# A change to a kernel

A Trainium2 kernel in raw Bass. Each change is traced through the code before it is run; then its result is given, and at the end why.

## The inputs

From the reference program:

~~~python
D_MODEL = 1024
BATCH = 1
SEQ = 512
DEPTH = 1
DEC_BATCH = 8
DEC_SEQ = 4
PAST_LEN = 4096
PAGE_SIZE = 128
N_BRANCH = 4
BRANCH_W = D_MODEL // N_BRANCH
GDN_H = 4
GDN_DK = 64
GDN_DV = BRANCH_W // GDN_H
HG_H = 4
HG_DK = 64
HG_DV = BRANCH_W // HG_H
SSD_H = 8
SSD_P = BRANCH_W // SSD_H
SSD_N = 64
SSD_G = 2
ML_H = 4
ML_DK = 64
ML_DV = BRANCH_W // ML_H
CONV_K = 4
CHUNK = 64
D_FF = -(-8 * D_MODEL // (3 * 256)) * 256
EPS = 1e-6
NEG = -1e30
GDN_CONV_W = 2 * GDN_H * GDN_DK + GDN_H * GDN_DV
SSD_CONV_W = SSD_H * SSD_P + 2 * SSD_G * SSD_N
IN_SPLITS = (GDN_CONV_W, GDN_H * GDN_DV, GDN_H, GDN_H,
             HG_H * HG_DK, HG_H * HG_DK, HG_H * HG_DV, HG_H * HG_DV,
             SSD_H * SSD_P, SSD_CONV_W, SSD_H,
             ML_H * ML_DK, ML_H * ML_DK, ML_H * ML_DV, ML_H * ML_DV, ML_H, ML_H,
             N_BRANCH * D_MODEL)
kernel_name = 'hybrid_gdn_hgrn2_ssd_mlstm_step'
~~~

The reference program's inputs, by name, type and shape:

~~~text
x_prompt: float32 [1, 512, 1024]
x_sample: float32 [8, 4, 1024]
c_prompt: float32 [1, 1024]
c_sample: float32 [8, 1024]
state_gdn: float32 [1, 8, 4, 64, 64]
state_gdn_conv: float32 [1, 8, 3, 768]
state_hgrn: float32 [1, 8, 4, 64, 64]
state_ssd: float32 [1, 8, 8, 64, 32]
state_ssd_conv: float32 [1, 8, 3, 512]
state_mlstm_c: float32 [1, 8, 4, 64, 64]
state_mlstm_n: float32 [1, 8, 4, 64]
state_mlstm_m: float32 [1, 8, 4]
ada_w: float32 [1, 1024, 6144]
ada_b: float32 [1, 6144]
norm1_w: float32 [1, 1024]
norm2_w: float32 [1, 1024]
w_in: float32 [1, 1024, 7960]
gdn_conv_w: float32 [1, 4, 768]
gdn_conv_b: float32 [1, 768]
gdn_a_log: float32 [1, 4]
gdn_dt_bias: float32 [1, 4]
gdn_norm_w: float32 [1, 64]
hg_lb_logits: float32 [1, 256]
hg_norm_w: float32 [1, 64]
ssd_conv_w: float32 [1, 4, 512]
ssd_conv_b: float32 [1, 512]
ssd_a_log: float32 [1, 8]
ssd_dt_bias: float32 [1, 8]
ssd_d: float32 [1, 8]
ssd_norm_w: float32 [1, 256]
ml_b_i: float32 [1, 4]
ml_b_f: float32 [1, 4]
ml_norm_w: float32 [1, 64]
w_branch: float32 [1, 4, 256, 1024]
w_out: float32 [1, 1024, 1024]
ffn_w_in: float32 [1, 1024, 5632]
ffn_w_out: float32 [1, 2816, 1024]
final_norm_w: float32 [1024]
~~~

## The kernel

This version passes the check below. Parts that the changes do not touch are left out, as marked.

~~~python
from contextlib import ExitStack
import numpy as np
import concourse.bass as bass
from concourse import mybir
F32 = mybir.dt.float32
F32R = mybir.dt.float32r
U32 = mybir.dt.uint32
ALU = mybir.AluOpType
ACT = mybir.ActivationFunctionType
AX = mybir.AxisListType
P = 128
# ... lines 12 to 18 stand in the diff
HN = TA // 2
NT = T // P
FF = 2816
KF = FF // P
# ... lines 23 to 25 left out
R = 4
SLOT = 2048
MIX_ORDER = [0, 1, 2, 9, 10, 4, 5, 6, 11, 12, 13]
EARLY = 2 * len(MIX_ORDER)
MIX_ORDER += [8, 14]
Z_ORDER = [3, 7]
GROUP_COLS = [0, 256, 512, 768, 1032, 1288, 1544, 1800, 2056, 2312, 2568, 2832, 3088, 3344, 3600]
C_GB, C_GA, C_DT, C_MI, C_MF, C_GATE = 1024, 1028, 2824, 3856, 3860, 3864
# ... lines 34 to 41 left out
ADA_ORDER = [0, 1, 4, 5, 2, 3, 6, 7]
# ... lines 43 to 45 left out
LAG = 8
PIECE = KF // 2 * P
# ... lines 48 to 54 stand in the diff
V_SN, V_GN, V_HN, V_MN, V_2 = 122, 124, 125, 126, 127
def host_constants():
# ... lines 57 to 76 left out
class Chain:
    def __init__(self, sem, stages):
        self.sem, self.stages = sem, stages
        self.at = {(t, name): n for n, (t, name, _) in enumerate(stages)}
    def begin(self, eng, t, name):
        n = self.at[(t, name)]
        if n:
            eng.wait_ge(self.sem, n)
    def after(self, eng, t, name):
        eng.wait_ge(self.sem, self.at[(t, name)] + 1)
# ... lines 87 to 168 left out
ADA_READ = {v: RESULT[(u, 1)] + 1 for u, (kind, v) in enumerate(SEQUENCE) if kind == "ada"}
# ... lines 170 to 210 left out
def shared_order(chains):
    free = {"pe": 0.0, "dve": 0.0, "act": 0.0}
    at = {c: 0 for c in chains}
    when = {}
    ready = {c: 0.0 for c in chains}
    out, unit, part_, evac = [], 0, 0, []
# ... lines 217 to 221 left out
    while unit < UNITS or any(at[c] < len(chains[c]) for c in chains):
# ... lines 223 to 238 left out
        late, freed = when.get(("s", NT, "s_statec")), when.get(("x", ADA_READ[6]))
        late = max(late, freed + LOADED) if late is not None and freed is not None else None
        if split < (EARLY if late is None else len(mix_tiles)):
            e, side = stage_ // 2, stage_ % 2
# ... lines 243 to 280 left out
        elif c == "x":
# ... lines 282 to 288 left out
            if part_ == PARTS[kind]:
                unit, part_ = unit + 1, 0
# ... lines 291 to 300 left out
def trunk(nc, A, O):
    ctx = ExitStack()
    with ctx:
        ctx.enter_context(nc.allow_non_contiguous_dma(reason="state vectors, a few KB"))
        def sb(name, shape):
            return ctx.enter_context(nc.sbuf_tensor(name, shape, F32))
        def sem(name):
            return ctx.enter_context(nc.semaphore(name))
        ps = ctx.enter_context(nc.psum_tensor("ps", [P, 8, 512], F32))
        cst = sb("cst", [P, K_N])
        vt = sb("vt", [P, V_2])
        mod = sb("mod", [P, 6 * KD, NB + 1])
        coef = sb("coef", [P, KD, NB + 1])
        rstd = sb("rstd", [P, TA])
        colp = sb("colp", [P, 4])
        hcol = sb("hcol", [P, 2, 6])
# ... lines 317 to 328 stand in the diff
        S_cn = sb("S_cn", [P, 2, 2, DK])
        S_c, S_n = S_cn[:, 0], S_cn[:, 1]
        Q_n = sb("Q_n", [P, 2, NB])
        eG = sb("eG", [P, 2, NB])
        eH = sb("eH", [P, 2, NB])
        eR = sb("eR", [P, 4, NB])
        twice = [("ring", [P, R, SLOT]),
# ... lines 336 to 347 stand in the diff
        ada_rows = part(4744, 2048)
        cT = part(C0 - 256, KD * 32).rearrange("p (k b) -> p k b", b=32)
        xT0 = part(0, KD * TA).rearrange("p (k n) -> p k n", n=TA)
        xT = xT0
# ... lines 352 to 375 left out
        h_lo = hT_parts[:, :, :]
        w_hi, w_lo = ([scr_parts[:, B0 + (2 * e + q) * PIECE:B0 + (2 * e + q + 1) * PIECE] for e in range(2)] for q in range(2))
        def mix_weights(i, e):
            n, c = load_of[("mixer", i // 2)], i % 2
            return (b[:, n % R, :].rearrange("p (k c) -> p k c", k=KD)[:, 4 * e:4 * e + 4, c * P:(c + 1) * P] for b in (ring, ring_parts))
        last_tile = 2 * len(MIX_ORDER) - 1
        def mix_hi(i, e):
            b = wx_hi[:, e, :] if i % 2 == 0 or i == last_tile else pj_parts[:, MO + e, 0:512]
# ... lines 384 to 390 stand in the diff
        rms = [[Er[:, :], Vr[:, :]]] + [[pj[:, f, :], pj[:, f + 1, :]] for f in (0, 2, 8)]
        gates = [pj[:, f, :] for f in GBUF] + [Er[:, :], Vr[:, :]]
        def piece(m):
# ... lines 394 to 399 left out
            if m < M_FFA:
                n, e = first["wout"] + (m - M_WOUT) // 2, m % 2
                return n, ring[:, n % R, :].rearrange("p (k c) -> p k c", k=KD)[:, :, e * P:(e + 1) * P]
            if m < M_FFB:
                n, e = first["ffa"] + (m - M_FFA) // 2, m % 2
                return n, ring[:, n % R, :].rearrange("p (k e c) -> p k e c", k=KD, e=2)[:, :, e, :]
# ... lines 406 to 413 stand in the diff
        ones = cst[:, K_ONE:K_ONE + P]
        def neg(t):
# ... lines 416 to 418 left out
        d_cst, d_vec, d_x, d_c, d_wsm, d_row, d_hist, d_st = (sem(n) for n in
            ("d_cst", "d_vec", "d_x", "d_c", "d_wsm", "d_row", "d_hist", "d_st"))
        d_q = {n: sem(f"d_q_{n}") for n in ("gdn", "hgrn", "ssd", "mlstm")}
        d_wb = [sem("d_wb0"), sem("d_wb1")]
        d_xout, d_xin = sem("d_xout"), sem("d_xin")
        d_tail_g, d_tail_s = sem("d_tail_g"), sem("d_tail_s")
        w_split_hi, w_split = sem("w_split_hi"), sem("w_split")
        w_done = sem("w_done")
        gate_read = sem("gate_read")
        act_hi, act_split = sem("act_hi"), sem("act_split")
        normed = sem("normed")
        high_done = sem("high_done")
        z_ready, rows_out = sem("z_ready"), sem("rows_out")
        q_out = {n: sem(f"q_out_{n}") for n in ("ssd", "gdn", "hgrn", "mlstm")}
        x_split_hi, x_split, x_half = sem("x_split_hi"), sem("x_split"), sem("x_half")
        h_split_hi, h_split = sem("h_split_hi"), sem("h_split")
        rms_ready, branch_ready = sem("rms_ready"), sem("branch_ready")
        merged = sem("merged")
        squared = sem("squared")
        y_ready, y_done, y_act, y_dve = (sem(n) for n in ("y_ready", "y_done", "y_act", "y_dve"))
        w_in_slot = [sem(f"w_in_slot{n}") for n in range(R)]
        w_used = sem("w_used")
        d_ada = [sem(f"d_ada{n}") for n in range(4)]
        x_turned, x_copied, x_squared, x_summed, turned = (sem(n) for n in ("x_turned", "x_copied", "x_squared", "x_summed", "turned"))
        zeroed, c_clear = sem("zeroed"), sem("c_clear")
# ... lines 444 to 449 stand in the diff
        pre = Chain(pre_s, [(0, n, e) for n, e in pre])
# ... lines 451 to 454 left out
        order = shared_order({"g": gdn.stages, "h": hgrn.stages, "s": rest.stages})
# ... lines 456 to 462 stand in the diff
        first, n = {}, 0
        for kind, count in phases:
            first[kind] = n
            n += count
        counts = dict(phases)
        window, last_unit, load_of = [("ada1", n) for n in range(4)], {}, {}
        for u, (kind, v) in enumerate(SEQUENCE):
# ... lines 470 to 474 left out
            if kind == "ada":
                for e in range(2):
# ... lines 477 to 489 stand in the diff
            sp.dma_start(xstok(pj), A["x_sample"].rearrange("b t d -> (b t) d")).then_inc(d_x, 16)
# ... lines 491 to 495 left out
            def load(kind, slot, idx):
                full = ring[:, slot, :]
                if kind in ("ada1", "ada2", "mixer", "z", "wout"):
                    src = kp({"ada1": "ada_w", "ada2": "ada_w", "mixer": "w_in", "z": "w_in", "wout": "w_out"}[kind])
                    if kind in ("mixer", "z"):
                        c0 = GROUP_COLS[(MIX_ORDER if kind == "mixer" else Z_ORDER)[idx]]
                    else:
                        c0 = {"ada1": ADA_ORDER[idx % 8] * 256, "ada2": 2048 + idx * 256}.get(kind, idx * 256)
                    dst = full.rearrange("p (k c) -> p k c", k=KD)
                    for h in range(2):
                        sp.dma_start(dst[:, 4 * h:4 * h + 4, :], src[:, 4 * h:4 * h + 4, bass.ds(c0, 256)]).then_inc(w_in_slot[slot], 16)
                elif kind == "gate":
                    dst = full.rearrange("p (k e c) -> p k e c", k=KD, e=2)
                    for e in range(2):
                        c0 = C_GATE + (2 * (idx % 2) + e) * D + idx // 2 * P
                        sp.dma_start(dst[:, :, e, :], kp("w_in")[:, :, c0:c0 + P]).then_inc(w_in_slot[slot], 16)
                elif kind == "ffa":
                    dst = full.rearrange("p (k e c) -> p k e c", k=KD, e=2)
                    for e in range(2):
                        sp.dma_start(dst[:, :, e, :], kp("ffn_w_in")[:, :, bass.ds(idx * P + e * FF, P)]).then_inc(w_in_slot[slot], 16)
                else:
                    dst = full[:, 0:11 * P].rearrange("p (k c) -> p k c", c=P)
                    e, d = idx
                    for k0, k1 in ((0, 6), (6, 11)):
                        sp.dma_start(dst[:, k0:k1, :], kp("ffn_w_out")[:, 11 * e + k0:11 * e + k1, bass.ds(d * P, P)]).then_inc(w_in_slot[slot], 16)
# ... lines 521 to 534 left out
            def slot_of(kind, idx):
                return (first[kind] + idx) % R
# ... lines 537 to 553 left out
            for at, c0, w in ((R_G, C_GA, 4), (R_S, C_DT, 8), (R_M, C_MF, 4), (R_B, C_GB, 4), (R_I, C_MI, 4)):
                sp.dma_start(wsm[:, :, at:at + w], kp("w_in")[:, :, c0:c0 + w]).then_inc(d_wsm, 16)
            for at, name, c in ((R_G, "gdn_dt_bias", 0), (R_S, "ssd_dt_bias", 0), (R_M, "ml_b_f", 0),
                                (R_G, "gdn_a_log", 1), (R_S, "ssd_a_log", 1), (R_M, "ml_b_i", 2)):
# ... lines 558 to 563 stand in the diff
                stored_at[0] += 16
            def heads(dst, S):
# ... lines 566 to 646 left out
            for idx in range(R):
                sp.wait_ge(w_split, M_GATE + 2 * (counts["gate"] - R + idx) + 2)
                load("wout", slot_of("wout", idx), idx)
                if idx % 2 == 0:
                    lift_weights(6 + idx // 2)
# ... lines 652 to 671 stand in the diff
                yt = ytok(pj, t)
                store(O[0][0, t * P:(t + 1) * P, :] if t < NT else O[1].rearrange("b t d -> (b t) d"), yt)
            sp.wait_ge(stored, stored_at[0])
# ... lines 675 to 679 left out
        def _(pool):
# ... lines 681 to 696 left out
        def _(pe):
# ... lines 698 to 756 left out
            def three(out, wh, wl, hi, lo, start, stop):
                mm(out, wh, hi, start, False)
                mm(out, wl, hi, False, False)
                return mm(out, wh, lo, False, stop)
# ... lines 761 to 1162 left out
            def rest_pe():
# ... lines 1164 to 1171 left out
                for n in range(3):
                    rest.begin(pe, PRE, f"s_rcol{n}")
                    for t in range(2 * n, min(2 * n + 2, NT + 1)):
                        c0, w = t * P, (P if t < NT else NS)
# ... lines 1176 to 1322 left out
            def product(m, bank, hi, lo, start=True, stop=True, at=None, tiles_split=None, tiles=act_split):
                pe.wait_ge(w_split, (m if at is None else at) + 1)
                wh, wl = parts(m)
                n = len(hi)
                for k in range(n):
                    if tiles_split is not None:
                        pe.wait_ge(tiles, tiles_split + k + 1)
                    for h in range(2):
                        c = slice(h * HN, (h + 1) * HN)
                        o = ps[:, bank + h, 0:HN]
                        mm(o, wh[:, k, :], hi[k][:, c], start and k == 0, False)
                        mm(o, wl[:, k, :], hi[k][:, c], False, False)
                        last = mm(o, wh[:, k, :], lo[k][:, c], False, stop and k == n - 1)
                last.then_inc(w_done, 1)
            h_parts = [h_hi[:, k, :] for k in range(KD)], [h_lo[:, k, :] for k in range(KD)]
            for k in range(M_WOUT + LAG):
# ... lines 1339 to 1349 left out
                if k >= M_GATE + LAG:
# ... lines 1351 to 1356 left out
                    if j >= 2:
                        pe.wait_ge(lin_read, j - 1)
# ... lines 1359 to 1363 left out
            pe.drain().then_inc(mid_s, 1)
            mid.begin(pe, 0, "ss2")
            for j in range(KD):
                if j >= 2:
                    pe.wait_ge(tile_read, tiles_before["wout"] + j - 1)
                product(M_WOUT + j, 2 * (j % 2), m_hi, m_lo, tiles_split=0 if j == 0 else None)
# ... lines 1370 to 1385 stand in the diff
                for e in range(2):
                    wh, wl = parts(M_FFA + e)
                    for h in range(2):
                        c = slice(h * HN, (h + 1) * HN)
                        last = three(ps[:, 4 * e + h, 0:HN], wh[:, k, :], wl[:, k, :], h_hi[:, k, c], h_lo[:, k, c], k == 0, k == KD - 1)
# ... lines 1391 to 1400 stand in the diff
                for e in range(2):
                    c = slice(11 * e, 11 * e + 11)
# ... lines 1403 to 1409 stand in the diff
            sum_squares(0, 1)
            def turn(t, bank, k0=0):
# ... lines 1412 to 1419 left out
            pe.drain().then_inc(mid_s, 1)
            pe.wait_ge(tile_read, tiles_before["ffb"] + KD)
# ... lines 1422 to 1433 left out
        def _(act):
# ... lines 1435 to 1456 left out
            two = lambda b: b.rearrange("p (h n) -> p h n", h=2)
            def weights_high(i, e):
                raw, _ = mix_weights(i, e)
# ... lines 1460 to 1482 left out
            def read_group(g):
# ... lines 1484 to 1493 left out
                else:
                    c0 = 16 + 4 * v
# ... lines 1496 to 1566 left out
            def rest_act():
# ... lines 1568 to 1589 left out
                for n, f in enumerate(CONV_S):
                    rest.begin(act, PRE, f"s_silu{n}")
                    act.activation(pj[:, f, :], s_acc[:, 544 * (n % 2):544 * (n % 2 + 1)], ACT.Silu).then_inc(rest_s, 1)
# ... lines 1593 to 1600 left out
            for chain, t, name, engine in order:
# ... lines 1602 to 1605 left out
                elif engine == "act":
                    next(gens[chain])
# ... lines 1608 to 1615 stand in the diff
            high(0)
            hgrn.after(act, PAIRS[-1], "h_outc1")
            high(1)
            def z_out(m):
                act.wait_ge(w_done, m + 1)
                act.wait_ge(q_out[("gdn", "hgrn")[m // 2]], 64)
                act.activation(two(pj[:, Z_TILES[m], :]), ps[:, 2 * (m % 2):2 * (m % 2) + 2, 0:HN], ACT.Copy).then_inc(gate_read, 1)
            def gate_out(k):
                act.wait_ge(w_done, M_GATE + k + 1)
                if k >= len(gates):
                    act.wait_ge(lin_read, k - len(gates) + 1)
                act.activation(two(gates[k % len(gates)]), ps[:, 2 * (k % 2):2 * (k % 2) + 2, 0:HN], ACT.Sigmoid).then_inc(gate_read, 1)
            def merged_high(d):
                act.wait_ge(merged, d + 1)
                act.activation(m_hi[d], merged_t(pj, d), ACT.Copy).then_inc(act_hi, 1)
# ... lines 1631 to 1654 left out
            for z in (GZ, GZ + 1, HG, HG + 1):
                act.activation(pj[:, z, :], pj[:, z, :], ACT.Silu).then_inc(z_ready, 1)
# ... lines 1657 to 1667 left out
            act.wait_ge(lin_done, 4 * KD - 3)
            merged_high(6)
# ... lines 1670 to 1706 stand in the diff
                w = P if t < NT else NS
                act.wait_ge(y_done, t + 1)
                act.activation(ytok(pj, t)[:, 0:512], ps[0:w, Y_BANK[t], :], ACT.Identity, scale=coef[0:w, 0, t:t + 1]).then_inc(y_act, 1)
        @block.vector
        def _(dve):
            MUL, ADD, SUB = ALU.mult, ALU.add, ALU.subtract
# ... lines 1713 to 1728 left out
            def done(chain):
                dve.drain().then_inc(chain.sem, 1)
# ... lines 1731 to 1740 left out
            for d in range(KD):
                dve.wait_ge(x_copied, d + 1)
                dve.tensor_tensor(hT[:, d, :], xT0[:, d, :], xT0[:, d, :], MUL).then_inc(x_squared, 1)
            def ada_bias(c0, c1):
                return vt[:, V_ADAB + c0:V_ADAB + c1].unsqueeze(2).to_broadcast([P, c1 - c0, 9])
            def first_modulation(k0):
                for c in (k0, KD + k0):
                    tt(mod[:, c:c + 4, :], ps[:, 2 + k0 // 4, c * 9:(c + 4) * 9].rearrange("p (c b) -> p c b", b=9), ada_bias(c, c + 4), ADD)
                coefficients(V_N1, 0, k0, k0 + 4)
# ... lines 1750 to 1763 stand in the diff
                dve.wait_ge(x_split_hi, 2 * i + e + 1)
                dve.tensor_tensor(lo, raw, mix_hi(i, e).bitcast(F32), SUB).then_inc(x_split, 1)
# ... lines 1766 to 1769 left out
            for k0 in (0, 4):
# ... lines 1771 to 1776 left out
                dve.wait_ge(h_split_hi, tile_count(k0) - 1)
                dve.tensor_tensor(h_lo[:, k0:k0 + 4, T:TA], hT[:, k0:k0 + 4, T:TA], h_hi[:, k0:k0 + 4, T:TA].bitcast(F32), SUB).then_inc(h_split, 1)
# ... lines 1779 to 1803 left out
            two = lambda b: b.rearrange("p (h n) -> p h n", h=2)
# ... lines 1805 to 2049 left out
            def gdn_dve():
                yield from gdn_pre()
                for t in PAIRS:
# ... lines 2053 to 2076 left out
                    for q in range(2):
                        own = cols[:, t:t + 2, 0, T_G + q:T_G + 4:2].unsqueeze(3).to_broadcast([P, 2, 2, DK])
                        side = lambda x: x[:, q * 256:(q + 1) * 256].rearrange("m (j p l) -> m j p l", j=2, p=2)
# ... lines 2080 to 2128 left out
            def hgrn_dve():
                yield from hgrn_pre()
                for t in PAIRS:
# ... lines 2132 to 2139 left out
                    def level_diff(n):
                        s = LEVELS[n]
                        x, e = (b.rearrange("k p (b i) -> k p b i", i=2 * s) for b in (g, E_))
                        mid = x[:, :, :, s - 1:s].to_broadcast([P, 2, w // (2 * s), s])
# ... lines 2144 to 2361 left out
            def low(m, at=None):
                _, src = piece(m)
                hi, lo = parts(m)
                dve.wait_ge(w_split_hi, (m if at is None else at) + 1)
                dve.tensor_tensor(lo, src, hi.bitcast(F32), SUB).then_inc(w_split, 1)
# ... lines 2367 to 2426 left out
            def residual(pieces, d, c0):
                par = d % 2
# ... lines 2429 to 2436 left out
                dve.drain().then_inc(tile_read, 1)
# ... lines 2438 to 2449 left out
                        dve.drain()
            for d in range(KD):
# ... lines 2452 to 2492 stand in the diff
                    low(M_FFB + 2 * d + 2)
                    low(M_FFB + 2 * d + 3)
                residual(M_FFB + 2 * d + 2, d, 40)
                square(d)
                dve.drain()
                dve.tensor_scalar(xT[:, d, :], xT[:, d, :], vt[:, V_NF + d:V_NF + d + 1], None, MUL).then_inc(y_ready, 1)
# ... lines 2499 to 2503 left out
            for t in range(NT + 1):
                w = P if t < NT else NS
                dve.wait_ge(y_done, t + 1)
                dve.tensor_scalar(ytok(pj, t)[:, 512:1024], ps[0:w, Y_BANK[t] + 1, :], coef[0:w, 0, t:t + 1], None, MUL).then_inc(y_dve, 1)
# ... lines 2508 to 2511 left out
    at = NT * D + 2 * D + (idx - R) * SLOT
# ... lines 2513 to 2555 left out
~~~

## The check

Each version is built for the chip and then run in the instruction-level simulator with its race detector on. The run must end, and the outputs must be finite and agree with the reference within bounds. A version can fail by a data race, a semaphore race, a deadlock, NaN or inf, wrong values, a read of memory that it has not written, or a refusal by the build. The simulator fills memory that was never written with NaN and refuses most reads of bytes that still belong to an earlier tile.

## Change 1, to the kernel above

~~~diff
--- before.py
+++ after.py
@@ -12,7 +12,8 @@
 D = 1024
 KD = D // P
 T = 512
-B0, C0, SCR = 5120, 8704, 11264
+B0, C0, SCR = 5120, 8704, 11520
+W0, WD = 4352, 1024
 NB, ND = 8, 4
 NS = NB * ND
 TA = T + NS
@@ -48,7 +49,10 @@
 M_GATE = len(Z_TILES)
 M_WOUT = M_GATE + 4 * KD
 M_FFA = M_WOUT + KD
-M_FFB = M_FFA + 2 * KF
+CL = 3
+SU = KF - CL
+M_FFB = M_FFA + 2 * CL
+LAST_UNIT = 7 * (SU - 1)
 K_ID, K_B64, K_ONE, K_NEGS, K_RST, K_OWN, K_SGN, K_SUM = 0, 128, 256, 384, 416, 960, 968, 969
 K_M64, K_NEG64, K_ID64, K_N = 978, 1362, 1426, 1490
 V_ADAB, V_N1, V_N2, V_NF, V_GCW, V_GCB, V_SCW, V_SCB, V_1 = 0, 48, 56, 64, 72, 96, 102, 118, 122
@@ -317,12 +321,9 @@
         dcol = sb("dcol", [P, 2])
         hrow = sb("hrow", [P, 264])
         cols = sb("cols", [P, NT + 1, 4, NCOL])
-        Rr = sb("Rr", [P, TA])
         Er = sb("Er", [P, TA])
         Vr = sb("Vr", [P, TA])
         pair_buf = (Er, Vr)
-        MTr = sb("MTr", [P, TA])
-        kg = sb("kg", [P, 2, TA])
         S_g = sb("S_g", [P, 2, DK])
         S_h = sb("S_h", [P, 2, DK])
         S_s = sb("S_s", [P, 4, 32])
@@ -336,12 +337,15 @@
                  ("hT", [P, KD, TA]),
                  ("pj", [P, 30, TA]),
                  ("scr", [P, SCR]),
-                 ("high", [P, KD, TA])]
+                 ("high", [P, KD, TA]),
+                 ("kg", [P, 2, TA]),
+                 ("MTr", [P, TA]),
+                 ("Rr", [P, TA])]
         guards = [nc.sbuf_tensor(name, shape, F32) for name, shape in twice]
-        ring, hT, pj, scr, _ = (g.__enter__() for g in guards)
+        ring, hT, pj, scr, _, kg, MTr, Rr = (g.__enter__() for g in guards)
         for g in reversed(guards):
             g.__exit__(None, None, None)
-        ring_parts, hT_parts, pj_parts, scr_parts, h_hi = (ctx.enter_context(nc.sbuf_tensor(name + "_parts", shape, F32R)) for name, shape in twice)
+        ring_parts, hT_parts, pj_parts, scr_parts, h_hi, kg_parts, MTr_parts, Rr_parts = (ctx.enter_context(nc.sbuf_tensor(name + "_parts", shape, F32R)) for name, shape in twice)
         x_out = nc.dram_tensor("x_scratch", [P, KD * TA], F32, kind="Internal").ap()
         def part(at, n):
             return scr[:, at:at + n]
@@ -384,7 +388,8 @@
             return b.rearrange("p (k c) -> p k c", c=P)
         m_hi = [pj_parts[:, f, :] for f in MERGED_HI]
         m_lo = [pj_parts[:, f, :] for f in MERGED]
-        f_hi = [pj_parts[:, i, :] for i in range(8)] + [h_hi[:, i, :] for i in range(8)] + [h_lo[:, i, :] for i in range(KF - 16)]
+        f_hi = ([pj_parts[:, i, :] for i in range(4)] + [h_hi[:, i, :] for i in range(4)] + [h_lo[:, i, :] for i in range(4)]
+                + [pj_parts[:, i, :] for i in range(4, 8)] + [h_hi[:, i, :] for i in range(4, 8)] + [h_lo[:, i, :] for i in range(4, 6)])
         f_lo = [pj_parts[:, 8 + i, :] for i in range(KF)]
         wb_slot = [kg[:, :, :].rearrange("p a n -> p (a n)")[:, 0:KD * P].rearrange("p (n c) -> p n c", c=P),
                    pj[:, 22:24, :].rearrange("p a n -> p (a n)")[:, 0:KD * P].rearrange("p (n c) -> p n c", c=P)]
@@ -406,8 +411,41 @@
             n = first["ffb"] + m - M_FFB
             return n, ring[:, n % R, 0:PIECE].rearrange("p (k c) -> p k c", c=P)
         def parts(m):
-            n = KD if m < M_FFB else KF // 2
-            return (b[m % 2][:, 0:n * P].rearrange("p (k c) -> p k c", c=P) for b in (w_hi, w_lo))
+            if m < M_WOUT:
+                return (b[m % 2][:, 0:KD * P].rearrange("p (k c) -> p k c", c=P) for b in (w_hi, w_lo))
+            if m < M_FFB:
+                at = W0 + WD * ((0, 3)[m % 2] if m < M_FFA else (0, 5, 3)[(m - M_FFA) % 3])
+                where = ((at, KD * P), (at + WD, KD * P))
+            else:
+                where = (((W0 + 4 * WD, PIECE), (W0 + 4 * WD + PIECE, PIECE)), ((W0, PIECE), (W0 + PIECE, PIECE)))[m % 2]
+            return (scr_parts[:, at:at + n].rearrange("p (k c) -> p k c", c=P) for at, n in where)
+        def double(s, j, f32=False):
+            at = W0 + WD * ((5 * s + j) % 7)
+            return (scr if f32 else scr_parts)[:, at:at + WD].rearrange("p (k c) -> p k c", c=P)
+        A_HIGH, S_LOW, S_HIGH, S4_BOTH, B_HIGH = range(5)
+        lower, upper = slice(0, 4), slice(4, 8)
+        def raw_unit(s, parts=False):
+            n = first["ffa"] + CL + s
+            return n, (ring_parts if parts else ring)[:, n % R, :].rearrange("p (k e c) -> p k e c", k=KD, e=2)
+        hn = pj[:, 22:30, :]
+        halves = (slice(0, HN), slice(HN, TA))
+        quarter = lambda t: t.rearrange("p a n -> p (a n)").rearrange("p (k n) -> p k n", n=HN)
+        T2_raw, T1_raw = quarter(pj[:, 2:4, :]), quarter(pj[:, 6:8, :])
+        T4_raw = [b[:, :].rearrange("p (k n) -> p k n", n=HN) for b in (MTr, Rr)]
+        T3_raw = hn[:, lower, halves[1]]
+        T2_hi, T2_lo, T1_hi, T1_lo = (quarter(pj_parts[:, at:at + 2, :]) for at in (0, 2, 4, 6))
+        T4_hi = quarter(kg_parts[:, :, :])
+        T4_lo = [b[:, :].rearrange("p (k n) -> p k n", n=HN) for b in (MTr_parts, Rr_parts)]
+        T3_hi, T3_lo = h_hi[:, lower, halves[1]], h_lo[:, lower, halves[1]]
+        first_copy, side = rstd[:, halves[0]], rstd[:, halves[1]]
+        def sw_banks(s):
+            return (2, 3, 6, 7) if s % 2 == 0 else (0, 1, 4, 5)
+        def sw_gate(s):
+            return pair_buf[(s + 1) % 2]
+        def s4_raw(s):
+            if s == 0:
+                return pj[:, 26, 0:512].rearrange("p (k c) -> p k c", c=P)
+            return double(s, S4_BOTH, True)[:, upper, :]
         ident = cst[:, K_ID:K_ID + P]
         sum_groups = cst[:, K_SUM:K_SUM + NB + 1]
         b64 = cst[:, K_B64:K_B64 + P]
@@ -444,6 +482,9 @@
         x_done, x_read = sem("x_done"), sem("x_read")
         tile_read = sem("tile_read")
         lin_done, lin_read = sem("lin_done"), sem("lin_read")
+        raw_ready, t_ready, t_high, t_split = (sem(n) for n in ("raw_ready", "t_ready", "t_high", "t_split"))
+        op_sum, op_high, op_split, op_done = (sem(n) for n in ("op_sum", "op_high", "op_split", "op_done"))
+        first_copied, side_read, silu_done, f_done = (sem(n) for n in ("first_copied", "side_read", "silu_done", "f_done"))
         stored = sem("stored")
         pre_s, gdn_s, hgrn_s, rest_s, mid_s = sem("pre"), sem("gdn"), sem("hgrn"), sem("rest"), sem("mid")
         pre = [("silc", "act"), ("ct", "pe"), ("ctc", "dve"), ("xc", "act"), ("rs1", "act"), ("norm1", "act")]
@@ -456,7 +497,7 @@
         mid = [("mod2", "dve")]
         for n in range(4):
             mid += [(f"o_sq{n}", "dve"), (f"o_ss{n}", "pe"), (f"o_rs{n}", "act")]
-        mid += [("up", "pe"), ("upc", "dve"), ("ss2", "pe"), ("rs2", "act"), ("ffa", "pe"), ("ffac", "dve"), ("ss3", "pe"),
+        mid += [("up", "pe"), ("upc", "dve"), ("ss2", "pe"), ("rs2", "act"), ("ss3", "pe"),
                 ("rs3", "act"), ("cols3", "pe"), ("colc3", "dve")]
         mid = Chain(mid_s, [(0, n, e) for n, e in mid])
         phases = [("ada1", 4), ("window", len(MIX_ORDER) + 16), ("z", len(Z_ORDER)), ("gate", 16), ("wout", 4), ("ffa", 22), ("ffb", 16)]
@@ -477,13 +518,14 @@
                     load_of[("ada2", 2 * v + e)] = len(window)
                     window.append(("ada2", 2 * v + e))
                     last_unit[("ada2", 2 * v + e)] = RESULT[(u, 1)]
-        tiles_before = {"wout": 0, "ffa": 8, "ffb": 30}
+        tiles_before = {"wout": 0, "ffa": KD, "ffb": KD + CL}
         def landed(eng, slot, n):
             if isinstance(n, int):
                 eng.wait_ge(w_in_slot[slot], 32 * (n // R + 1))
             else:
                 eng.wait_ge(w_in_slot[slot], n * (32 // R) + (32 - slot * (32 // R)))
         block = ctx.enter_context(nc.Block())
+        stored_early = 0
         @block.sync
         def _(sp):
             sp.dma_start(xtok(pj), A["x_prompt"][0].rearrange("(a p) d -> p a d", p=P)).then_inc(d_x, 16)
@@ -558,6 +600,7 @@
                 w = A[name].shape[1]
                 sp.dma_start(colp[at:at + w, c:c + 1], A[name].rearrange("o h -> h o")).then_inc(d_row, 16)
             sp.dma_start(hrow[64:68, 0:NB * 5:5], A["state_mlstm_m"][0].rearrange("b h -> h b")).then_inc(d_st, 16)
+            nonlocal stored_early
             stored_at = [0]
             def store(dst, src):
                 sp.dma_start(dst, src).then_inc(stored, 16)
@@ -652,20 +695,20 @@
             for idx in range(R):
                 sp.wait_ge(w_split, M_WOUT + 2 * idx + 2)
                 load("ffa", slot_of("ffa", idx), idx)
-            with sp.Fori(0, 4) as i:
-                for r in range(R):
-                    sp.wait_ge(w_split, i * (2 * R) + (M_FFA + 2 * r + 2))
-                    load("ffa", slot_of("ffa", r), i * R + (R + r))
-            for idx in range(5 * R, counts["ffa"]):
-                sp.wait_ge(w_split, M_FFA + 2 * (idx - R) + 2)
+            for idx in range(R, counts["ffa"]):
+                if idx - R < CL:
+                    sp.wait_ge(w_split, M_FFA + 2 * (idx - R) + 2)
+                else:
+                    sp.wait_ge(op_done, 7 * (idx - R - CL) + 6)
                 load("ffa", slot_of("ffa", idx), idx)
             for idx in range(R):
-                sp.wait_ge(w_split, M_FFB - 2 * (R - idx) + 2)
+                sp.wait_ge(op_done, 7 * (SU - R + idx) + 6)
                 load("ffb", slot_of("ffb", idx), (idx % 2, idx // 2))
             with sp.Fori(0, 3) as i:
                 for r in range(R):
                     sp.wait_ge(w_split, i * R + (M_FFB + r + 1))
                     load("ffb", slot_of("ffb", r), (r % 2, i * 2 + (2 + r // 2)))
+            stored_early = stored_at[0]
             for t in range(NT + 1):
                 sp.wait_ge(y_act, t + 1)
                 sp.wait_ge(y_dve, t + 1)
@@ -1370,16 +1413,15 @@
             for n in range(2):
                 sum_squares(n, 0)
             pe.drain().then_inc(mid_s, 1)
-            mid.begin(pe, 0, "ffa")
             pe.wait_ge(act_split, KD + 1)
             def ffa(idx, par):
                 later = not isinstance(idx, int) or idx >= 2
                 if later:
                     pe.wait_ge(tile_read, idx + (tiles_before["ffa"] - 1))
-                product(M_FFA, 2 * par, *h_parts, at=idx * 2 + M_FFA)
+                product(M_FFA + 2 * idx, 2 * par, *h_parts)
                 if later:
                     pe.wait_ge(lin_read, idx + (4 * KD - 1))
-                product(M_FFA + 1, 4 + 2 * par, *h_parts, at=idx * 2 + (M_FFA + 1))
+                product(M_FFA + 2 * idx + 1, 4 + 2 * par, *h_parts)
             pe.wait_ge(w_split, M_FFA + 2)
             for k in range(KD):
                 pe.wait_ge(act_split, KD + 2 + k)
@@ -1391,10 +1433,44 @@
                     if k == KD - 1:
                         last.then_inc(w_done, 1)
             ffa(1, 1)
-            with pe.Fori(0, KF // 2 - 1) as i:
-                for r in range(2):
-                    ffa(i * 2 + (2 + r), r)
-            pe.drain().then_inc(mid_s, 1)
+            ffa(2, 0)
+            def seventh(bank, w, w_low, b, b_low, start):
+                o = ps[:, bank, 0:HN]
+                for k in range(4):
+                    last = three(o, w[:, k, :], w_low[:, k, :], b(k), b_low(k), start and k == 0, k == 3)
+                last.then_inc(op_done, 1)
+            def unit(s):
+                b0, b1, b2, b3 = sw_banks(s)
+                _, low_ = raw_unit(s, True)
+                a_hi, s_lo, s_hi, s4, b_hi = (double(s, j) for j in range(5))
+                at = lambda t: lambda k: t[:, k, :]
+                of_h = lambda k0, c: ((lambda k: h_hi[:, k0 + k, c]), (lambda k: h_lo[:, k0 + k, c]))
+                pe.wait_ge(op_split, 5 * s + 1)
+                if s < 2:
+                    pe.wait_ge(tile_read, tiles_before["ffa"] + s + 2)
+                    pe.wait_ge(lin_read, 4 * KD + s + 2)
+                else:
+                    pe.wait_ge(silu_done, 2 * (s - 2) + 1)
+                seventh(b0, a_hi[:, lower, :], low_[:, lower, 0, :], *of_h(0, halves[0]), True)
+                pe.wait_ge(op_split, 5 * s + (4 if s else 2))
+                pe.wait_ge(t_split, 1)
+                if s >= 2:
+                    pe.wait_ge(side_read, 4 * (s - 1))
+                seventh(b1, s_hi[:, upper, :], s_lo[:, upper, :], at(T2_hi), at(T2_lo), True)
+                if s == 0:
+                    pe.wait_ge(op_split, 3)
+                    pe.wait_ge(t_split, 5)
+                seventh(b3, b_hi[:, lower, :], low_[:, lower, 1, :], at(T3_hi), at(T3_lo), True)
+                seventh(b2, s_hi[:, lower, :], s_lo[:, lower, :], at(T1_hi), at(T1_lo), True)
+                pe.wait_ge(op_split, 5 * s + 5)
+                pe.wait_ge(first_copied, s + 1)
+                seventh(b0, a_hi[:, upper, :], low_[:, upper, 0, :], *of_h(4, halves[0]), False)
+                pe.wait_ge(side_read, 4 * s + 1)
+                seventh(b3, b_hi[:, upper, :], low_[:, upper, 1, :], at(T4_hi), lambda k: T4_lo[k // 2][:, k % 2, :], False)
+                pe.wait_ge(side_read, 4 * s + 2)
+                seventh(b2, s4[:, lower, :], s4[:, upper, :], *of_h(4, halves[1]), False)
+            for s in range(SU):
+                unit(s)
             def ffb(d, par, kind):
                 if kind == "later":
                     pe.wait_ge(tile_read, d + (tiles_before["ffb"] - 1))
@@ -1403,7 +1479,7 @@
                     product(M_FFB + e, 2 * par, f_hi[c], f_lo[c], e == 0, e == 1, at=d * 2 + (M_FFB + e),
                             tiles_split=2 * KD + 1 + 11 * e if kind == "first" else None)
             for d in range(2):
-                pe.wait_ge(tile_read, tiles_before["ffb"] + (d - 1))
+                pe.wait_ge(f_done, SU - 1 + d)
                 ffb(d, d, "first" if d == 0 else "second")
             for d in range(2, KD):
                 ffb(d, d % 2, "later")
@@ -1608,8 +1684,12 @@
             def high(m, at=None, n_at=None):
                 n, src = piece(m)
                 landed(act, n % R, n if n_at is None else n_at)
-                if m >= 2:
-                    act.wait_ge(w_done, (m if at is None else at) + (-1))
+                if m < M_FFA and m >= 2:
+                    act.wait_ge(w_done, m - 1)
+                elif M_FFA <= m < M_FFB:
+                    act.wait_ge(w_done, (M_FFA - 1, M_FFA - 8, M_FFA, M_FFA + 1, M_FFA + 2, M_FFA + 3)[m - M_FFA])
+                elif at is not None:
+                    act.wait_ge(w_done, at + (-1))
                 hi, _ = parts(m)
                 act.activation(hi, src, ACT.Copy).then_inc(w_split_hi, 1)
             rest.after(act, NT, "m_normc")
@@ -1670,37 +1750,116 @@
             merged_high(7)
             for j in range(KD):
                 high(M_WOUT + j + 2)
+            high(M_FFA + 2)
             rsqrt(mid, "rs2", two(rstd[:, :]), ps[:, 4:6, 0:HN], 1.0 / D)
             act.wait_ge(normed, KD + 3)
-            act.activation(h_hi[:, :, T:TA], hT[:, :, T:TA], ACT.Copy).then_inc(high_done, 1)
+            act.activation(h_hi[:, :, T:TA], hn[:, :, T:TA], ACT.Copy).then_inc(high_done, 1)
             for k in range(KD):
                 act.wait_ge(normed, KD + k + 4)
-                act.activation(h_hi[:, k, 0:T], hT[:, k, 0:T], ACT.Identity, bias=mod[:, 24 + k, 0:1]).then_inc(high_done, 1)
-            def ff_act(i, r, last=False):
-                e = r % 2
-                m = M_FFA + 2 * ((r + 1) % R) if not last else M_FFB
-                for q in range(2):
-                    at = i * 2 + (M_FFA + 2 + q)
-                    high(m + q, at=at, n_at=i + (first["ffa"] + 1) if not last else None)
-                    if q == 0:
-                        act.wait_ge(w_done, i * 2 + (M_FFA + 1))
-                        act.wait_ge(lin_read, i + (4 * KD - 1))
-                        act.activation(two(pair_buf[e][:, :]), ps[:, 2 * e:2 * e + 2, 0:HN], ACT.Silu).then_inc(tile_read, 1)
-            with act.Fori(0, KF // R) as i:
-                for r in range(R):
-                    ff_act(i * R + r, r)
-            ff_act(KF - 2, 0)
-            for k in range(8):
+                act.activation(h_hi[:, k, 0:T], hn[:, k, 0:T], ACT.Identity, bias=mod[:, 24 + k, 0:1]).then_inc(high_done, 1)
+            for k in range(KD):
+                act.wait_ge(act_split, KD + 2 + k)
+                act.activation(hn[:, k, 0:T], hn[:, k, 0:T], ACT.Identity, bias=mod[:, 24 + k, 0:1]).then_inc(raw_ready, 1)
+            def silu(i):
+                e = i % 2
+                act.wait_ge(w_done, i * 2 + (M_FFA + 1))
+                act.wait_ge(lin_read, i + (4 * KD - 1))
+                act.activation(two(pair_buf[e][:, :]), ps[:, 2 * e:2 * e + 2, 0:HN], ACT.Silu).then_inc(tile_read, 1)
+            def freed(s, j):
+                if s > 1 or s == 1 and j >= 2:
+                    back, op = ((2, 7), (2, 6), (1, 5), (1, 4), (1, 4))[j]
+                    act.wait_ge(op_done, 7 * (s - back) + op)
+                elif s == 1:
+                    act.wait_ge(w_done, M_FFA + 5)
+                else:
+                    act.wait_ge(w_done, (M_FFA + 4, M_FFA + 4, M_FFA, M_FFA + 6, M_FFA + 6)[j])
+            def high_a(s):
+                n, raw = raw_unit(s)
+                landed(act, n % R, n)
+                freed(s, A_HIGH)
+                act.activation(double(s, A_HIGH), raw[:, :, 0, :], ACT.Copy).then_inc(op_high, 1)
+            def high_b(s):
+                _, raw = raw_unit(s)
+                act.wait_ge(op_sum, 3 * s + 2)
+                freed(s, B_HIGH)
+                act.activation(double(s, B_HIGH), raw[:, :, 1, :], ACT.Copy).then_inc(op_high, 1)
+            def high_s4(s):
+                act.wait_ge(op_sum, 3 * s + 3)
+                freed(s, S4_BOTH)
+                act.activation(double(s, S4_BOTH)[:, lower, :], s4_raw(s), ACT.Copy).then_inc(op_high, 1)
+            def high_s(s):
+                act.wait_ge(op_sum, 3 * s + 1)
+                freed(s, S_HIGH)
+                act.activation(double(s, S_HIGH), double(s, S_LOW, True), ACT.Copy).then_inc(op_high, 1)
+            def copy_first(s):
+                act.wait_ge(op_done, 7 * s + 1)
+                if s:
+                    act.wait_ge(side_read, 4 * (s - 1) + 1)
+                act.activation(first_copy, ps[:, sw_banks(s)[0], 0:HN], ACT.Copy).then_inc(first_copied, 1)
+            def silu_a(s):
+                act.wait_ge(op_done, 7 * s + 5)
+                if s >= 2:
+                    act.wait_ge(f_done, s - 1)
+                else:
+                    act.wait_ge(lin_read, 4 * KD + s + 2)
+                act.activation(sw_gate(s)[:, halves[0]], ps[:, sw_banks(s)[0], 0:HN], ACT.Silu).then_inc(silu_done, 1)
+            def silu_b(s):
+                act.wait_ge(side_read, 4 * s + 4)
+                act.activation(sw_gate(s)[:, halves[1]], sw_gate(s)[:, halves[1]], ACT.Silu).then_inc(silu_done, 1)
+            silu(0)
+            high(M_FFA + 3)
+            high(M_FFA + 4)
+            act.wait_ge(t_ready, 1)
+            act.activation(T2_hi, T2_raw, ACT.Copy).then_inc(t_high, 1)
+            act.activation(T1_hi, T1_raw, ACT.Copy).then_inc(t_high, 1)
+            silu(1)
+            high(M_FFA + 5)
+            for n in range(2):
+                act.activation(T4_hi[:, 2 * n:2 * n + 2, :], T4_raw[n], ACT.Copy).then_inc(t_high, 1)
+            high_a(0)
+            high_s(0)
+            silu(2)
+            high_b(0)
+            act.wait_ge(t_ready, 2)
+            act.activation(T3_hi, T3_raw, ACT.Copy).then_inc(t_high, 1)
+            high_s4(0)
+            for s in range(SU):
+                if s:
+                    silu_b(s - 1)
+                if s + 1 < SU:
+                    high_a(s + 1)
+                copy_first(s)
+                if s + 1 < SU:
+                    high_b(s + 1)
+                    high_s4(s + 1)
+                    silu_a(s)
+                    high_s(s + 1)
+            def f_high(k):
                 act.activation(f_hi[k], pj[:, 8 + k, :], ACT.Copy).then_inc(act_hi, 1)
-            ff_act(KF - 1, 1, last=True)
-            mid.after(act, 0, "ffac")
-            for k in range(8, KF):
-                act.activation(f_hi[k], pj[:, 8 + k, :], ACT.Copy).then_inc(act_hi, 1)
+            act.wait_ge(op_done, LAST_UNIT)
+            high(M_FFB)
+            act.wait_ge(f_done, SU - 1)
+            act.wait_ge(op_done, LAST_UNIT + 2)
+            for k in range(4):
+                f_high(k)
+            act.wait_ge(op_done, LAST_UNIT + 3)
+            for k in range(4, 6):
+                f_high(k)
+            silu_a(SU - 1)
+            for k in range(6, 11):
+                f_high(k)
+            silu_b(SU - 1)
+            act.wait_ge(op_done, LAST_UNIT + 7)
+            high(M_FFB + 1)
+            for k in range(11, KF):
+                if k == KF - 1:
+                    act.wait_ge(f_done, SU)
+                f_high(k)
             with act.Fori(0, 3) as i:
                 for r in range(R):
                     high(M_FFB + (2 + r) % R, at=i * R + (M_FFB + 2 + r), n_at=i * R + (first["ffb"] + 2 + r))
             for q in range(2):
-                high(M_FFB + 14 + q)
+                high(M_FFB + 14 + q, at=M_FFB + 14 + q, n_at=first["ffb"] + 14 + q)
             rsqrt(mid, "rs3", two(rstd[:, :]), ps[:, 4:6, 0:HN], 1.0 / D)
             mid.after(act, 0, "colc3")
             for t in range(NT + 1):
@@ -1750,14 +1909,14 @@
             def coefficients(w0, c0, a=0, b=KD):
                 ts(coef[:, a:b, :], mod[:, c0 + KD + a:c0 + KD + b, :], 1.0, None, ADD)
                 tt(coef[:, a:b, :], coef[:, a:b, :], vt[:, w0 + a:w0 + b].unsqueeze(2).to_broadcast([P, b - a, 9]), MUL)
-            def normalise_samples(x, c0, a=0, b=KD):
-                hs = hT[:, a:b, T:TA]
+            def normalise_samples(x, c0, a=0, b=KD, out=hT):
+                hs = out[:, a:b, T:TA]
                 h4 = hs.rearrange("p k (b t) -> p k b t", t=ND)
                 tt(hs, x[:, a:b, T:TA], rstd[:, T:TA].unsqueeze(1).to_broadcast([P, b - a, NS]), MUL)
                 tt(h4, h4, coef[:, a:b, 1:9].unsqueeze(3).to_broadcast([P, b - a, NB, ND]), MUL)
                 dve.tensor_tensor(h4, h4, mod[:, c0 + a:c0 + b, 1:9].unsqueeze(3).to_broadcast([P, b - a, NB, ND]), ADD)
-            def normalise(x, k):
-                dve.scalar_tensor_tensor(out=hT[:, k, 0:T], in0=x[:, k, 0:T], scalar=coef[:, k, 0:1], in1=rstd[:, 0:T],
+            def normalise(x, k, out=hT):
+                dve.scalar_tensor_tensor(out=out[:, k, 0:T], in0=x[:, k, 0:T], scalar=coef[:, k, 0:1], in1=rstd[:, 0:T],
                                          op0=MUL, op1=MUL).then_inc(normed, 1)
             def weights_low(i, e):
                 raw, lo = mix_weights(i, e)
@@ -2452,41 +2611,162 @@
                 low(M_WOUT + d + 2)
                 residual(M_WOUT + d + 1, d, 16)
                 square(d)
+            low(M_FFA + 2)
             coefficients(V_N2, 24)
             mid.after(dve, 0, "rs2")
-            normalise_samples(xT, 24)
+            normalise_samples(xT, 24, out=hn)
             dve.drain().then_inc(normed, 1)
-            normalise(xT, 0)
+            normalise(xT, 0, hn)
             dve.wait_ge(high_done, 1)
-            dve.tensor_tensor(h_lo[:, :, T:TA], hT[:, :, T:TA], h_hi[:, :, T:TA].bitcast(F32), SUB).then_inc(act_split, 1)
+            dve.tensor_tensor(h_lo[:, :, T:TA], hn[:, :, T:TA], h_hi[:, :, T:TA].bitcast(F32), SUB).then_inc(act_split, 1)
             for k in range(KD):
                 if k + 1 < KD:
-                    normalise(xT, k + 1)
+                    normalise(xT, k + 1, hn)
                 dve.wait_ge(high_done, k + 2)
-                dve.scalar_tensor_tensor(out=h_lo[:, k, 0:T], in0=hT[:, k, 0:T], scalar=mod[:, 24 + k, 0:1],
+                dve.scalar_tensor_tensor(out=h_lo[:, k, 0:T], in0=hn[:, k, 0:T], scalar=mod[:, 24 + k, 0:1],
                                          in1=h_hi[:, k, 0:T].bitcast(F32), op0=ADD, op1=SUB).then_inc(act_split, 1)
-            def ff_dve(i, r, last=False):
-                e = r % 2
-                m = M_FFA + 2 * ((r + 1) % R) if not last else M_FFB
-                low(m, at=i * 2 + (M_FFA + 2))
-                low(m + 1, at=i * 2 + (M_FFA + 3))
+            def ff_join(i):
+                e = i % 2
                 dve.wait_ge(tile_read, i + (tiles_before["ffa"] + 1))
                 dve.wait_ge(w_done, i * 2 + (M_FFA + 2))
-                out = pj[:, 8 + i, :] if isinstance(i, int) else pj[:, bass.ds(i + 8, 1), :].rearrange("p o n -> p (o n)")
+                out = pj[:, 8 + i, :]
                 dve.tensor_tensor(two(out), two(pair_buf[e][:, :]), ps[:, 4 + 2 * e:6 + 2 * e, 0:HN], MUL).then_inc(lin_read, 1)
-            with dve.Fori(0, KF // R) as i:
-                for r in range(R):
-                    ff_dve(i * R + r, r)
+            def freed(s, j):
+                if s > 1 or s == 1 and j >= 2:
+                    back, op = ((2, 7), (2, 6), (1, 5), (1, 4), (1, 4))[j]
+                    dve.wait_ge(op_done, 7 * (s - back) + op)
+                elif s == 1:
+                    dve.wait_ge(w_done, M_FFA + 5)
+                else:
+                    dve.wait_ge(w_done, (M_FFA + 4, M_FFA + 4, M_FFA, M_FFA + 6, M_FFA + 6)[j])
+            def sums(s):
+                n, raw = raw_unit(s)
+                s_raw = double(s, S_LOW, True)
+                landed(dve, n % R, n)
+                freed(s, S_LOW)
+                dve.tensor_tensor(s_raw[:, lower, :], raw[:, lower, 1, :], raw[:, upper, 1, :], ADD)
+                dve.drain()
+                dve.tensor_tensor(s_raw[:, upper, :], s_raw[:, lower, :], raw[:, lower, 0, :], SUB).then_inc(op_sum, 1)
+                dve.tensor_tensor(raw[:, lower, 1, :], raw[:, lower, 0, :], raw[:, lower, 1, :], SUB).then_inc(op_sum, 1)
+            def sum_4(s):
+                _, raw = raw_unit(s)
+                if s:
+                    freed(s, S4_BOTH)
+                dve.drain()
+                dve.tensor_tensor(s4_raw(s), raw[:, upper, 0, :], double(s, S_LOW, True)[:, upper, :], SUB).then_inc(op_sum, 1)
+            def low_a(s, half, n):
+                _, raw = raw_unit(s)
+                _, out = raw_unit(s, True)
+                dve.wait_ge(op_high, 4 * s + n)
+                if half is lower:
+                    dve.drain()
+                dve.tensor_tensor(out[:, half, 0, :], raw[:, half, 0, :], double(s, A_HIGH)[:, half, :].bitcast(F32), SUB).then_inc(op_split, 1)
+            def low_b(s, n):
+                _, raw = raw_unit(s)
+                _, out = raw_unit(s, True)
+                dve.wait_ge(op_high, 4 * s + n)
+                dve.tensor_tensor(out[:, :, 1, :], raw[:, :, 1, :], double(s, B_HIGH).bitcast(F32), SUB).then_inc(op_split, 1)
+            def low_s4(s, n):
+                if s == 0:
+                    freed(s, S4_BOTH)
+                dve.wait_ge(op_high, 4 * s + n)
+                dve.tensor_tensor(double(s, S4_BOTH)[:, upper, :], s4_raw(s), double(s, S4_BOTH)[:, lower, :].bitcast(F32), SUB).then_inc(op_split, 1)
+            def low_s(s, n):
+                dve.wait_ge(op_high, 4 * s + n)
+                dve.tensor_tensor(double(s, S_LOW), double(s, S_LOW, True), double(s, S_HIGH).bitcast(F32), SUB).then_inc(op_split, 1)
+            out_tile = lambda s: pj[:, 8 + CL + s, :]
+            def second_side(s):
+                dve.wait_ge(first_copied, s + 1)
+                dve.wait_ge(op_done, 7 * s + 2)
+                dve.tensor_tensor(side, first_copy, ps[:, sw_banks(s)[1], 0:HN], ADD)
+            def third_side(s):
+                dve.wait_ge(op_done, 7 * s + 3)
+                dve.drain()
+                dve.tensor_tensor(out_tile(s)[:, halves[1]], side, ps[:, sw_banks(s)[3], 0:HN], ADD).then_inc(side_read, 1)
+            def up_second(s):
+                dve.wait_ge(op_done, 7 * s + 4)
+                dve.drain()
+                o = out_tile(s)[:, halves[1]]
+                dve.tensor_tensor(o, o, ps[:, sw_banks(s)[2], 0:HN], ADD).then_inc(side_read, 1)
+            def up_first(s):
+                dve.wait_ge(op_done, 7 * s + 6)
+                dve.tensor_tensor(out_tile(s)[:, halves[0]], side, ps[:, sw_banks(s)[3], 0:HN], ADD).then_inc(side_read, 1)
+            def gate_second(s):
+                dve.wait_ge(op_done, 7 * s + 7)
+                dve.tensor_tensor(sw_gate(s)[:, halves[1]], side, ps[:, sw_banks(s)[2], 0:HN], ADD).then_inc(side_read, 1)
+            def gate_times_up(s):
+                dve.wait_ge(silu_done, 2 * s + 2)
+                o = out_tile(s)
+                dve.tensor_tensor(o, o, sw_gate(s)[:, :], MUL).then_inc(f_done, 1)
             def ff_low(k):
                 dve.wait_ge(act_hi, KD + k + 1)
                 dve.tensor_tensor(f_lo[k], pj[:, 8 + k, :], f_hi[k].bitcast(F32), SUB).then_inc(act_split, 1)
-            ff_dve(KF - 2, 0)
-            for k in range(8):
+            ff_join(0)
+            low(M_FFA + 3)
+            low(M_FFA + 4)
+            dve.wait_ge(raw_ready, KD)
+            dve.tensor_tensor(T1_raw, hn[:, lower, halves[1]], hn[:, lower, halves[0]], SUB)
+            dve.drain()
+            dve.tensor_tensor(T2_raw, hn[:, upper, halves[1]], T1_raw, SUB)
+            dve.wait_ge(stored, stored_early)
+            dve.drain()
+            for n in range(2):
+                i = dve.tensor_tensor(T4_raw[n], hn[:, 4 + 2 * n:6 + 2 * n, halves[0]], T2_raw[:, 2 * n:2 * n + 2, :], SUB)
+            dve.drain().then_inc(t_ready, 1)
+            dve.tensor_tensor(T3_raw, hn[:, upper, halves[1]], hn[:, lower, halves[1]], SUB).then_inc(t_ready, 1)
+            dve.wait_ge(t_high, 2)
+            dve.tensor_tensor(T2_lo, T2_raw, T2_hi.bitcast(F32), SUB).then_inc(t_split, 1)
+            dve.tensor_tensor(T1_lo, T1_raw, T1_hi.bitcast(F32), SUB).then_inc(t_split, 1)
+            ff_join(1)
+            low(M_FFA + 5)
+            sums(0)
+            sum_4(0)
+            low_a(0, lower, 1)
+            low_s(0, 2)
+            dve.wait_ge(t_high, 4)
+            for n in range(2):
+                dve.tensor_tensor(T4_lo[n], T4_raw[n], T4_hi[:, 2 * n:2 * n + 2, :].bitcast(F32), SUB).then_inc(t_split, 1)
+            ff_join(2)
+            low_b(0, 3)
+            dve.wait_ge(t_high, 5)
+            dve.tensor_tensor(T3_lo, T3_raw, T3_hi.bitcast(F32), SUB).then_inc(t_split, 1)
+            low_s4(0, 4)
+            low_a(0, upper, 4)
+            for s in range(SU):
+                prepare = s + 1 < SU
+                if s:
+                    gate_second(s - 1)
+                if prepare:
+                    sums(s + 1)
+                    low_a(s + 1, lower, 1)
+                second_side(s)
+                if s:
+                    gate_times_up(s - 1)
+                third_side(s)
+                if prepare:
+                    sum_4(s + 1)
+                    up_second(s)
+                    low_b(s + 1, 2)
+                    low_s4(s + 1, 3)
+                    up_first(s)
+                    low_s(s + 1, 4)
+                    low_a(s + 1, upper, 4)
+            s = SU - 1
+            up_second(s)
+            dve.wait_ge(op_done, LAST_UNIT + 5)
+            low(M_FFB)
+            for k in range(4):
                 ff_low(k)
-            ff_dve(KF - 1, 1, last=True)
-            mid.begin(dve, 0, "ffac")
-            done(mid)
-            for k in range(8, KF):
+            up_first(s)
+            for k in range(4, 6):
+                ff_low(k)
+            gate_second(s)
+            for k in range(6, 11):
+                ff_low(k)
+            dve.drain()
+            gate_times_up(s)
+            low(M_FFB + 1)
+            for k in range(11, KF):
                 ff_low(k)
             for d in range(KD):
                 if d < KD - 1:
~~~

### Trace

1. Hunks in order.
 - SCR 11264→11520; W0=4352, WD=1024 added.
 - CL=3, SU=19, M_FFA=44, M_FFB=50, LAST_UNIT=126.
 - kg, MTr and Rr move into the twice-allocated list and gain F32R aliases.
 - f_hi is reordered, `parts` gets new addresses, `double` is a ring of 7 weight slots, and T1..T4 get buffers.
 - 12 semaphores are added; mid loses "ffa" and "ffac"; tiles_before changes.
 - `stored_early` is recorded, and ffa/ffb loads are gated by op_done.
 - PE: three plain FFN tiles, then 19 seven-product units.
 - ACT `high` waits change, and unit operand preparation is added.
 - DVE normalises into hn = pj 22..29, then does sums, splits and joins.

2. Is the algebra right? Take A11/A12 = gate lower/upper, A21/A22 = up lower/upper, and B by K half and token half. `sums` gives S1=A21+A22, S2=S1-A11, and S3=A11-A21 in place; `sum_4` gives A12-S2. T1=B12-B11, T2=B22-T1, T3=B22-B12, and T4_raw=B21-T2, the negative of the usual T4. Bank b3 holds P7, then adds A22·T4_raw; side=P1+P6. Up first half is side+b3, up second half is side+P7+P5, gate first half is b0=P1+P2, and gate second half is side+P5+S4·B22. These are the Winograd identities, signs included.

3. Shapes: two 544-wide tiles hold 4×272 columns; MTr and Rr hold 2×272 each. A product has 272 columns, inside a bank. Each join takes one PSUM operand. W0+7·1024=11520=SCR, so slots end exactly at the buffer, and W0 equals xT's 8·544 words.

4. Weight addresses. m=36 takes 4352..6400 with w_done≥35, so m=34 (5120..7552) is finished. m=37 takes 7424..9472 after m=35. M_FFA (slots 0-1) waits 43, so m=42 is done. M_FFA+1 (slots 5-6) waits 36, past m=35. M_FFA+2 waits 44. M_FFA+3, +4 and +5 wait 45, 46 and 47, which are the products of M_FFA, +1 and +2, their previous holders. Earlier users of words 4352..5120 are in left-out lines.

5. Slot ring. Unit 0 uses slots 0..4: slots 0/1 need the product of M_FFA+3 (`M_FFA + 4`), slots 3/4 that of M_FFA+5 (`M_FFA + 6`). Unit 1 uses 5,6,0,1,2; slots 5/6 wait `M_FFA + 5`. Slot 0 held A_HIGH(0), last read by seventh 5; slot 1 held S_LOW(0) and slot 2 S_HIGH(0), both last read by seventh 4: table (1,5),(1,4),(1,4). Unit 2 begins at slots 3,4, S4_BOTH(0) and B_HIGH(0), last read by sevenths 7 and 6: (2,7),(2,6). The pattern repeats by 5s+j-7.

6. Split counts. For s=0 DVE increments op_split in the order a-lower, s, b, s4, a-upper; PE waits 1, 2, 3, 5. For later s the order is a-lower, b, s4, s, a-upper; PE waits 5s+1, 5s+4, 5s+5. ACT's op_high order is a,s,b,s4 at s=0 and a,b,s4,s later; the low calls' arguments match. high_b's 3s+2 follows S3's in-place write, and high_s4's 3s+3 follows sum_4.

7. PSUM. Unit 0 has banks 2,3,6,7: tile_read≥10 and lin_read≥34 mean silu(1) and ff_join(1) are done. Unit 1 has 0,1,4,5 with 11 and 35. For s≥2, silu_done≥2(s-2)+1 frees b0, and side_read≥4(s-1) frees the other three, since second_side precedes third_side on DVE. Could PE re-enter b0 while ACT copies it? `pe.wait_ge(first_copied, s + 1)` stops that; seventh 6 waits third_side by 4s+1 and seventh 7 waits up_second by 4s+2. The Trainium skill allows a synchronised read inside an accumulation group.

8. T buffers. T3_hi overwrites h_hi lower, second half, which the plain tiles read. Is the third tile done? high_b(0) runs just before on ACT and waited w_done≥M_FFA+6. T3_lo follows ff_join(2), with the same count. raw_ready=8 precedes the T sums, and each in-place bias add waits act_split KD+2+k, so the h_lo read is finished. T4_raw waits `stored_early`, traced in the sync body before the vector body; it covers stores already issued. s4_raw(0) reuses pj 26 after all T reads on DVE.

9. DVE visibility. The skill says its pipeline flush is not a data fence, so each dependent pair needs a wait or drain. sums drains between S1 and S2; sum_4, low_a lower, third_side and up_second drain. For s=17, gate_times_up comes with no preceding sums drain: is up_first(17) visible? It waits silu_done≥36; silu_b(17) waited side_read≥72, which counts up_first and gate_second. The final join is drained too.

10. Progress, s=0: ACT does high_a(1), copy_first(0) after op 1, high_b(1) and high_s4(1) after op 4, silu_a(0) after op 5, high_s(1). DVE does sums(1), low_a(1), second_side(0), third_side(0), sum_4(1), up_second(0), then the lows. PE's seventh 6 needs third_side (op 3), seventh 7 needs up_second (op 4); no later operand is needed by an earlier product. At s=9, high_a(10) needs op 63, unit 8 whole, whose seventh 7 needs up_second(8) from the earlier iteration. No cycle appears. The startup sequence also proceeds: silu(0) → ff_join(0) → T sums → T2/T1 high → silu(1) → ff_join(1).

11. gate buffer: silu_a(s) waits f_done≥s-1, so gate_times_up(s-2) has released the same buffer; units 0 and 1 wait lin_read 34 and 35.

12. Ring loads. idx 4..6 wait w_split 46, 48, 50. idx 7 waits op_done 6, the last product that reads unit 0's raw low parts. Then ffb idx 0 waits 7·15+6=111, for unit 15's slot (73%4=77%4=1). Matches.

13. Ending. Unit 18 starts at slot 6, then 0,1,2,3. M_FFB high covers 8448..9856 (slots 4,5) after op 126, when unit 17 is done. Its low reaches 11264, into slot 6, A_HIGH(18), read by seventh 5: `dve.wait_ge(op_done, LAST_UNIT + 5)` closes it. M_FFB+1 uses 4352..7168, slots 0..2; ACT waits LAST_UNIT+7. f_high 0..3 overwrite T2 after 128; 4..10 overwrite h/T3 lower after 129; the rest after 133. k=21 waits f_done 19.

14. ffb d=0 takes banks 0,1 with f_done 18, unit 17's last reads; d=1 takes 2,3 with 19. w_done is 50=M_FFB here because units never touch it, so the loop's `at + (-1)` still works. tile_read is 11=KD+CL, and `later` waits d+10, correct. mid's ss3 follows rs2 causally.

15. Space grows only 1 KiB per partition net (kg, MTr, Rr merely move); the exact total cannot be formed from the printed declarations. Twelve more semaphores cannot be totalled exactly, though printed ones are around a hundred.

16. Weighing: no printed wait is short and no cycle is found. The riskiest new access is DVE's M_FFB low write into slot 6 while unit 18 runs, closed by the LAST_UNIT+5 wait. Residual doubt lies in the left-out users of pj 22..29 and of scratch words 4352..5120, and in the space total. The forecast is a pass.

Verdict before the run: it passes the check (chance of passing: 82 in 100).

### Result

The version passed the check. It also gave the right result on a Trainium2 chip.

## Why change 1 passed

A near version read memory that it had not written, or went out of bounds:

~~~text
RuntimeError: Attempt to read data for sbuf tensor scr (id: 29) accessed memory that's potentially conflicting with
  - scr_parts (line 348, 
~~~

From that version to this one:

~~~diff
--- before.py
+++ after.py
@@ -2659,18 +2659,20 @@
                 _, out = raw_unit(s, True)
                 dve.wait_ge(op_high, 4 * s + n)
-                dve.tensor_tensor(out[:, half, 0, :], raw[:, half, 0, :], double(s, A_HIGH, True)[:, half, :], SUB).then_inc(op_split, 1)
+                if half is lower:
+                    dve.drain()
+                dve.tensor_tensor(out[:, half, 0, :], raw[:, half, 0, :], double(s, A_HIGH)[:, half, :].bitcast(F32), SUB).then_inc(op_split, 1)
             def low_b(s, n):
                 _, raw = raw_unit(s)
                 _, out = raw_unit(s, True)
                 dve.wait_ge(op_high, 4 * s + n)
-                dve.tensor_tensor(out[:, :, 1, :], raw[:, :, 1, :], double(s, B_HIGH, True), SUB).then_inc(op_split, 1)
+                dve.tensor_tensor(out[:, :, 1, :], raw[:, :, 1, :], double(s, B_HIGH).bitcast(F32), SUB).then_inc(op_split, 1)
             def low_s4(s, n):
                 if s == 0:
                     freed(s, S4_BOTH)
                 dve.wait_ge(op_high, 4 * s + n)
-                dve.tensor_tensor(double(s, S4_BOTH)[:, upper, :], s4_raw(s), double(s, S4_BOTH, True)[:, lower, :], SUB).then_inc(op_split, 1)
+                dve.tensor_tensor(double(s, S4_BOTH)[:, upper, :], s4_raw(s), double(s, S4_BOTH)[:, lower, :].bitcast(F32), SUB).then_inc(op_split, 1)
             def low_s(s, n):
                 dve.wait_ge(op_high, 4 * s + n)
-                dve.tensor_tensor(double(s, S_LOW), double(s, S_LOW, True), double(s, S_HIGH, True), SUB).then_inc(op_split, 1)
+                dve.tensor_tensor(double(s, S_LOW), double(s, S_LOW, True), double(s, S_HIGH).bitcast(F32), SUB).then_inc(op_split, 1)
             out_tile = lambda s: pj[:, 8 + CL + s, :]
             def second_side(s):
~~~

The easiest place to break is the pairing of `scr` with `scr_parts` over the same bytes. `double(s, j)` views a slot through `scr_parts`; its third argument `f32=True` selects `scr`. ACT writes the high part with `act.activation(double(s, A_HIGH), ...)`, so the bytes belong to `scr_parts`.

The near version subtracted `double(s, A_HIGH, True)`, and B_HIGH, S_HIGH and the lower half of S4_BOTH likewise. These read through `scr` what `scr_parts` had written. The message names that pair of tensors, but no instruction; `low_a(0, lower, 1)` is likely, being the first such call on DVE. The passing lines use `double(s, A_HIGH)[:, half, :].bitcast(F32)`, which keeps the tensor and changes only the dtype.

The remaining `True` reads are sound: `sums` writes S1 and S2 through `scr`, `sum_4` and `high_s` read them there, and only then does `low_s` put `scr_parts` over them. `s4_raw` follows the same order.

The deciding rule, that most reads through one tensor of bytes last written through its alias are refused, comes from the message and the check's text. The added `dve.drain()` before the in-place `low_a` also differs; no run isolates it.

The trace in hindsight. The forecast was right. The slot, semaphore, bank and ending counts in steps 4 to 7 and 10 to 14 recount correctly, and they settled the ordering. One number is off: step 15 says of semaphores "printed ones are around a hundred"; the printed ones, the 12 new ones included, come to 84.

No step asks through which alias each byte is written and then read. So the near version's fault lay outside the trace, although step 1 noted the F32R aliases.

Steps 4, 15 and 16 left the earlier scratch users, pj 22..29 and the space total open, on left-out lines, and step 15 the semaphore total too. The build and run settle these for the check, and the chip run gave a right result.

To carry over. Where two tensors of different dtype share bytes, check for each read which tensor wrote those bytes last, and use `.bitcast` on that tensor rather than the other name.
